# A change to a kernel

A Trainium2 kernel in raw Bass. Each change is traced through the code before it is run; then its result is given, and at the end why.

## The inputs

From the reference program:

~~~python
D_MODEL = 1024
BATCH = 1
SEQ = 256
DEPTH = 2
D_MLSTM = D_MODEL
N_MLSTM_HEADS = 4
MLSTM_HEAD_DIM = D_MLSTM // N_MLSTM_HEADS
D_CONV = D_MODEL
N_CONV_GROUPS = 8
D_MIX = D_MLSTM + D_CONV
D_IN_PROJ = 2 * D_MLSTM + 2 * D_CONV
MLSTM_CONV_K = 4
CONFORMER_CONV_K = 31
CHUNK = 128
D_FF = 4 * D_MODEL
N_ADA = 6
EPS = 1e-6
DEPTH_2 = 1
MEM_LEN = 256
RMS_EPS = 1e-6
NEG_INF = -1e30
FORCE = 1e6
POOL_WINDOWS = (2, 4, 8, 16)
POOL_GROUPS = len(POOL_WINDOWS)
POOL_GROUP_DIM = D_MODEL // 8
POOL_WIDTH = POOL_GROUPS * POOL_GROUP_DIM
NSA_HEADS = 16
NSA_KV_HEADS = 4
NSA_GROUP = NSA_HEADS // NSA_KV_HEADS
HEAD_DIM = 64
NSA_WIDTH = NSA_HEADS * HEAD_DIM
KV_WIDTH = NSA_KV_HEADS * HEAD_DIM
CMP_LEN = 32
CMP_STRIDE = 16
SEL_BLOCK = 64
N_SELECT = 16
WINDOW = 512
NSA_Q_BLOCK = 64
X_HEADS = 4
X_HEAD_DIM = 128
X_WIDTH = X_HEADS * X_HEAD_DIM
N_BUCKETS = 32
MAX_DISTANCE = 128
PEER_HEADS = 8
N_KEYS = 128
N_EXPERTS = N_KEYS * N_KEYS
PEER_QDIM = 256
PEER_HALF = PEER_QDIM // 2
def setup_inputs(seed=0):
    out = dict(first_inputs(seed))
    for name, value in second_inputs(seed + 1).items():
        if name != "x":
            out[name + "_2"] = value
    return out
def setup_inputs(seed=0):
    import zlib
    import numpy as np
    out = dict(_drawn_inputs(seed))
    spreads = {}
    factors = {'b_conv_m': 5.224,
     'g_mh': 3.716,
     'b_dw': 3.966,
     'g_cn': 2.967,
     'b_cn': 8.0,
     'pe_k_2': 64.0,
     'g_mem_2': 8.0,
     'g_ffn_2': 5.874,
     'rel_bias_2': 3.061,
     'pool_scale_2': 3.895}
    for name, (base, spread) in spreads.items():
        noise = np.random.default_rng([zlib.crc32(name.encode()), seed]).standard_normal(out[name].shape)
        drawn = base * np.exp(spread * noise) if base else spread * noise
        out[name] = __import__('jax').numpy.asarray(drawn.astype(out[name].dtype))
    for name, factor in factors.items():
        out[name] = (out[name] * factor).astype(out[name].dtype)
    return out
~~~

## The kernel

This version passes the check below. Parts that the changes do not touch are left out, as marked.

~~~python
from contextlib import ExitStack
import concourse.bass as bass
import numpy as np
from concourse import mybir
ALU = mybir.AluOpType
ACT = mybir.ActivationFunctionType
AX = mybir.AxisListType
F32 = mybir.dt.float32
U32 = mybir.dt.uint32
P = 128
T = 256
D = 1024
CT = D // P
DEPTH = 2
# ... lines 15 to 21 left out
SLOT = 2048
RING = 4
ADA_TILES = 48
ADA_FIRST = 16
# ... lines 26 to 29 left out
B_ADA, G_PRE_MIX, G_PRE_MLP, G_POST_MIX, G_POST_MLP = 0, 48, 56, 64, 72
# ... lines 31 to 33 left out
NH, G, R, HD = 16, 4, 4, 64
N_BUCKETS = 32
CMP_LEN, CMP_STRIDE = 32, 16
NCMP = (T - CMP_LEN) // CMP_STRIDE + 1
# ... lines 38 to 40 left out
PH, TOPK = 8, 16
NBUF = 12
NDIAG = 8
BATCH = 2
LAG = 2
SLOTS = 2 * PH * TOPK
SINGLES = SLOTS - 8
# ... lines 48 to 58 stand in the diff
FILL = [["pool0", "pool1"], ["gm0", "gm1"], ["gm2", "gm3"], ["gm4", "gm5"], ["gm6", "gm7"], ["gm8", "gm9"],
        ["mix", "gm10", "gm11"], ["pool_out0", "pool_out1"], ["nsa_out0", "nsa_out1"], ["nsa_out2", "nsa_out3"]]
def weight_jobs():
    jobs = []
    for l in range(DEPTH):
# ... lines 64 to 73 left out
        for j in range(16):
            jobs.append(("w_ff2", l, j))
        jobs.append(("memv1", 2, 1) if l else ("memk1", 2, 0))
    for j in ("kcmp", "vcmp", "q0", "q1", "q2", "q3", "ksel", "vsel", "kwin", "vwin", "qx0", "qx1"):
# ... lines 78 to 84 stand in the diff
    if name in ("w_in", "w_ff1"):
        return a[name][l][:, 256 * j:256 * j + 256]
    if name == "w_out":
        return a[name][l][:, P * j:P * j + P]
    if name == "w_ff2":
        return a[name][l][2048 * (j % 2):2048 * (j % 2) + 2048, P * (j // 2):P * (j // 2) + P]
    if name in ("q0", "q1", "q2", "q3"):
        starts = [512 + 256 * int(name[1]) + HD * (r + 2 * hf) for r in range(2) for hf in range(2)]
        return np.concatenate([a["w_in_2"][0][:, c:c + HD] for c in starts], axis=1)
    parts = ("kcmp", "vcmp", "ksel", "vsel", "kwin", "vwin")
    if name in parts:
        c = KV0 + 256 * parts.index(name)
        return a["w_in_2"][0][:, c:c + 256]
    base = name.rstrip("0123456789")
    j = int(name[len(base):])
    if base in ("pool", "qx", "gm"):
        c = {"pool": 0, "qx": QX0, "gm": GM0}[base] + 256 * j
        return a["w_in_2"][0][:, c:c + 256]
    if base in ("memk", "memv"):
        c = 512 * (base == "memv") + 256 * j
        return a["w_mem_kv_2"][0][:, c:c + 256]
    if base in ("pool_out", "x_out"):
        return a[f"w_{base}_2"][0][:, 512 * j:512 * j + 512]
    w = {"nsa_out": "w_nsa_out_2", "peer_q": "w_peer_q_2"}[base]
    return a[w][0][:, 256 * j:256 * j + 256]
def by_partition(w):
    k, n = w.shape
    return w.reshape(k // P, P, n).transpose(1, 0, 2).reshape(P, k // P * n)
def lay_out(a):
# ... lines 114 to 131 left out
    for m, w in enumerate(cmp):
        for lo in (0, HD):
            out["wcmp"][m, lo:lo + HD, :, lo:lo + HD] = w
# ... lines 135 to 140 stand in the diff
    for n in ("c", "b_gates", "mem_2", "rel_bias_2", "g_ffn_2", "g_final_2"):
        out[n] = a[n]
# ... lines 143 to 160 left out
def build_program(nc, a, out):
    ctx = ExitStack()
    with ctx:
        def sb(name, shape, dt=F32):
            return ctx.enter_context(nc.sbuf_tensor(name, shape, dt))
# ... lines 166 to 169 left out
        region = sb("region", [P, 32768])
        at = 0
# ... lines 172 to 183 left out
        def piece(lo, n):
            return region[:, lo:lo + n]
        gm = piece(0, 6144).rearrange("p (c t) -> p c t", t=T)
# ... lines 187 to 190 left out
        merged = piece(10240, 2048).rearrange("p (c t) -> p c t", t=T)
        q2T = piece(12288, 2048).rearrange("p (c t) -> p c t", t=T)
        cmpT = piece(14336, 1024).rearrange("p (m c t) -> p m c t", m=2, t=T)
        oxT = piece(14336, 1024).rearrange("p (c t) -> p c t", t=T)
# ... lines 195 to 210 left out
        s_sb = piece(0, 4096).rearrange("p (b c t) -> p b c t", b=PH, t=P)
        h_tok = piece(8192, 2048).rearrange("p (s d) -> p s d", s=2)
        x_tok = xT[:, :, :].rearrange("p c t -> p (c t)").rearrange("p (s d) -> p s d", s=2)
# ... lines 214 to 222 stand in the diff
        row_square = tmp[:, 2:4, :].rearrange("p c t -> p (c t)")
        aside = sb("aside", [P, SLOT + D])
        memT = aside[:, 0:SLOT].rearrange("p (c t) -> p c t", t=T)
# ... lines 226 to 232 left out
        def small_piece(lo, n, rows=P):
            return small[0:rows, lo:lo + n]
        first = sb("first", [P, 2080])
# ... lines 236 to 292 left out
        half = small_piece(256, 64).bitcast(U32).rearrange("p (c k) -> p c k", c=2)
        half_f = small_piece(320, 64).rearrange("p (c k) -> p c k", c=2)
        part = small_piece(384, 64).rearrange("p (c k) -> p c k", c=2)
        ids = small_piece(448, 256).bitcast(U32)
        half_ids = small_piece(1472, 4).bitcast(U32)
        gate = small_piece(704, 256).rearrange("p (u k) -> p u k", k=TOPK)
        gsum = sb("gsum", [P, 2 * PH])
        v_mean = gsum[:, 8:16]
        dots = small_piece(960, 256).rearrange("p (u k) -> p u k", k=TOPK)
        wgt = small_piece(1216, 256).rearrange("p (u k) -> p u k", k=TOPK)
        query_late = [aside[:, 0:SLOT], first[:, 0:SLOT], small_piece(1536, SLOT)]
        iota16 = sb("iota16", [P, TOPK])
        bias_dram = nc.dram_tensor("bias_dram", (P, NH, 512), F32, kind="Internal").ap()
        pj = [ctx.enter_context(nc.psum_tensor(f"pj{i}", [P, 2, T], F32)) for i in range(2)]
# ... lines 307 to 309 left out
        def sem(name):
            if name not in sems:
                sems[name] = ctx.enter_context(nc.semaphore(name))
            return sems[name]
        ring_full = [sem(f"ring_full{i}") for i in range(RING)]
        jobs = weight_jobs()
        job_at = {j: n for n, j in enumerate(jobs)}
# ... lines 317 to 320 left out
        MERGE_BANKS, GATE_BANK, banks = [], None, 60 * DEPTH + 1
# ... lines 322 to 324 left out
        GATE_BANK = banks
        banks += 1
        for (g, s), names in zip(UNITS, FILL):
            for k, name in enumerate(names):
# ... lines 329 to 331 left out
                elif name[:7] == "nsa_out":
                    MERGE_BANKS.append(banks % 2)
                    banks += 1
                else:
                    banks += 2 if name == "mix" else 1
# ... lines 337 to 343 stand in the diff
            sp.dma_start(c_act, a["c"].partition_broadcast(P)).then_inc(sem("c_in"), 16)
            n = 0
# ... lines 346 to 371 left out
            for n, (name, l, j) in enumerate(jobs):
                if n >= RING:
                    sp.wait_ge(sem("slot_used"), n - RING + 1)
# ... lines 375 to 377 left out
                elif name == "gm0":
                    sp.dma_start(query_late[0], a["query_late"][0]).then_inc(sem("late_in"), 16)
# ... lines 380 to 386 stand in the diff
            sp.wait_ge(sem("scores_kept"), len(UNITS))
            sp.dma_start(g_fin, a["g_final_2"].partition_broadcast(P)).then_inc(sem("late_in"), 16)
            sp.wait_ge(sem("u_used"), SLOTS)
            for n, (s, lo, hi) in enumerate(((0, 0, D), (1, 0, 512), (1, 512, D))):
                sp.wait_ge(sem("out_ready"), n + 1)
                sp.dma_start(out[0, P * s:P * s + P, lo:hi], h_tok[:, s, lo:hi]).then_inc(sem("out_done"), 16)
            sp.wait_ge(sem("out_done"), 48)
        @block.gpsimd
        def _(pool):
# ... lines 396 to 446 left out
            for s in range(2):
                n = P * (s + 1)
                src = bass.AP(tensor=bias_dram.tensor, offset=255 - P * s, ap=[[NH * 512 - 1, P], [512, NH], [1, n]])
                pool.dma_start(bias[s], src).then_inc(sem("toeplitz_in"), 16)
# ... lines 451 to 458 left out
            for j in range(3):
# ... lines 460 to 465 stand in the diff
                if n == 0 or n == 8:
# ... lines 467 to 474 stand in the diff
                    pool.wait_ge(sem("sums_open"), 2)
                if n >= NBUF:
                    pool.wait_ge(sem("v_used"), n - NBUF + 1)
                if n >= SLOTS - 2:
                    break
                nc.gpsimd.indirect_dma_start(
                    out=uv[n % NBUF], out_offset=None, in_=a["peer_uv"],
                    in_offset=bass.IndirectOffsetOnAxis(ap=ids[:, n:n + 1], axis=0)).then_inc(sem(f"uv_row{n % NBUF}"), 16)
            halves = a["peer_uv"].rearrange("n (h d) -> (n h) d", h=2)
            pool.wait_ge(sem("ids_ready"), 2 * PH + 2)
            for hf in range(2):
                for n in range(SLOTS - 2, SLOTS):
                    pool.wait_ge(sem("v_used"), n - NBUF + (3 if hf else 1))
                    i = 2 * hf + n % 2
                    nc.gpsimd.indirect_dma_start(
                        out=uv[n % NBUF][:, D * hf:D * hf + D], out_offset=None, in_=halves,
                        in_offset=bass.IndirectOffsetOnAxis(ap=half_ids[:, i:i + 1], axis=0)).then_inc(sem(f"uv_row{n % NBUF + 2 * hf}"), 16)
        @block.tensor
        def _(pe):
            bank = 0
            emptied = {"proj_drained": 0, "merge_drained": 0}
            emptied_at = []
            def take_bank(by="proj_drained", other=False):
                nonlocal bank
                if bank >= 2 and not other:
                    pe.wait_ge(sem(emptied_at[bank - 2][0]), emptied_at[bank - 2][1])
                emptied[by] += 1
                emptied_at.append((by, emptied[by]))
                bank += 1
                return pj[(bank - 1) % 2]
# ... lines 505 to 524 left out
            def norm_pair(n):
                name, half = (("memk0", 1), ("memk1", 0), ("memv1", 0), ("memv1", 1))[n]
# ... lines 527 to 546 left out
                    i.then_inc(sem("slot_used"), 1)
# ... lines 548 to 567 left out
                    i.then_inc(sem("slot_used"), 1)
            def wide(name, l, js, first_wait=None):
                if first_wait is not None:
                    banks = [take_bank(), take_bank()]
# ... lines 572 to 578 left out
                                i.then_inc(sem("slot_used"), 1)
# ... lines 580 to 584 left out
            def wide_first(js):
                banks = [take_bank(), take_bank()]
# ... lines 587 to 591 left out
                        i.then_inc(sem("slot_used"), 1)
# ... lines 593 to 599 left out
            for l in range(DEPTH):
# ... lines 601 to 752 left out
                        i.then_inc(sem("slot_used"), 1)
# ... lines 754 to 769 left out
                for c in range(CT):
                    at = 2 * (c % 4) + c // 4
# ... lines 772 to 798 left out
                    i.then_inc(sem("slot_used"), 1)
# ... lines 800 to 802 left out
            def columns(name, src, by="proj_drained", k_tiles=CT, tiles=(0, 1), last=True):
                w = second_slot(name).rearrange("p (k n) -> p k n", k=k_tiles)
                b = take_bank(by)
                for n, m in enumerate(tiles):
                    for k in range(k_tiles):
                        i = nc.tensor.matmul(b[:, n, :], w[:, k, P * m:P * m + P], src[:, k, :], start=(k == 0), stop=(k == k_tiles - 1))
                if last:
                    i.then_inc(sem("slot_used"), 1)
                else:
                    i.then_inc(sem("half_slot"), 1)
# ... lines 813 to 818 left out
                i.then_inc(sem("slot_used"), 1)
# ... lines 820 to 826 left out
                        i.then_inc(sem("slot_used"), 1)
# ... lines 828 to 833 left out
                i.then_inc(sem("slot_used"), 1)
# ... lines 835 to 847 left out
            for m in range(2):
                for k in range(CT):
                    i = nc.tensor.matmul(pair[0][:, m, :], w[:, k, P * m:P * m + P], hT[:, k, :], start=(k == 0), stop=(k == CT - 1))
                    if m and k == CT - 1:
                        i.then_inc(sem("slot_used"), 1)
                    i = nc.tensor.matmul(pair[1][:, 0, 48 * m:48 * m + 48], hT[:, k, P * m:P * m + P], wgn[:, k, :], start=(k == 0), stop=(k == CT - 1))
                if m == 0:
                    pe.wait_ge(sem("cmp_kept"), 1)
                    for n in range(2):
                        lo, hi = 32 * n, 32 * n + 2 * NCMP
# ... lines 858 to 860 left out
            def scores(u):
# ... lines 862 to 864 left out
                if g == "x":
                    for h in range(XH):
                        i = nc.tensor.matmul(st[:, h, :], qxT[:, h, P * s:P * s + P], kxT[:, h, :], start=True, stop=True)
                    i.then_inc(sem("scores2_made"), 1)
# ... lines 869 to 875 left out
                compressed(0).then_inc(sem("scores2_made"), 1)
# ... lines 877 to 881 left out
                pe.wait_ge(sem("scores2_made"), 2 * u + 1)
                compressed(HD).then_inc(sem("scores2_made"), 1)
# ... lines 884 to 886 left out
            columns("qx1", hT)
            pe.wait_ge(sem("cmp_kept"), 2)
            for g in range(2):
# ... lines 890 to 900 stand in the diff
                spare = ms[1].rearrange("p a t -> p (a t)")
                pe.wait_ge(sem("probs_ready"), u + 1)
# ... lines 903 to 935 left out
            def fill(name):
# ... lines 937 to 944 left out
                elif name[:8] == "pool_out":
                    pe.wait_ge(sem("mix_kept"), 1)
                    columns(name, poolT, by="merge_drained", k_tiles=4, last=False)
                    columns(name, poolT, by="merge_drained", k_tiles=4, tiles=(2, 3))
                elif name[:7] == "nsa_out":
                    pe.wait_ge(sem("o_kept"), 2 * G)
                    columns(name, oT, by="merge_drained")
                else:
                    columns(name, hT)
            for u in range(len(UNITS)):
                if u + 1 < len(UNITS):
                    scores(u + 1)
                fill(FILL[u][0])
# ... lines 958 to 982 stand in the diff
                for hf in range(2):
                    i = nc.tensor.matmul(acc[:, s, 512 * hf:512 * hf + 512], ident[:, :], x_tok[:, s, 512 * hf:512 * hf + 512], start=True, stop=False)
                i.then_inc(sem("sums_open"), 1)
            def to_channels(s):
                for hf in range(2):
                    pe.wait_ge(sem("tok_ready"), 3 * s + hf + 1)
                    b = take_bank().rearrange("p a t -> p (a t)")
                    for c in range(4):
# ... lines 991 to 997 stand in the diff
                    pe.wait_ge(sem("sub_scores_kept"), h)
                for s in tiles:
# ... lines 1000 to 1012 left out
            def peer_query(j, part):
                nonlocal query_bank
                late = j - (PH - 3)
                if late < 0:
                    w = second_slot(f"peer_q{j}").rearrange("p (k n) -> p k n", k=CT)
                else:
                    pe.wait_ge(sem("late_in"), 64)
                    w = query_late[late].rearrange("p (k n) -> p k n", k=CT)
                if part == 0:
                    query_bank = take_bank()
                m, k0 = part // 2, 4 * (part % 2)
                for k in range(k0, k0 + 4):
                    i = nc.tensor.matmul(query_bank[:, m, :], w[:, k, P * m:P * m + P], hT[:, k, :], start=(k == 0), stop=(k == CT - 1))
# ... lines 1026 to 1039 stand in the diff
            open_sums(1)
            pe.wait_ge(sem("sub_scores_kept"), 1)
            sub_scores(0, (1,))
# ... lines 1043 to 1051 stand in the diff
                    pe.wait_ge(sem(f"uv_row{m % NBUF + 2}"), 16 * (m // NBUF + 1))
                for hf in range(2):
                    i = nc.tensor.matmul(acc[:, u % 2, 512 * hf:512 * hf + 512], diag[:, m % NDIAG, :], uv[m % NBUF][:, D + 512 * hf:D + 512 * hf + 512],
# ... lines 1055 to 1059 left out
        def _(act):
            steps = 0
            def link(i):
                nonlocal steps
                steps += 1
                i.then_inc(sem("act_step"), 1)
                act.wait_ge(sem("act_step"), steps)
# ... lines 1067 to 1070 left out
            def std_x():
# ... lines 1072 to 1074 left out
                nc.scalar.activation(x_inv, x_pos, ACT.Sqrt, bias=eps_col[:, 0:1], scale=1.0 / D).then_inc(sem("x_std"), 1)
            def norm_pair(n):
                act.wait_ge(sem("sums_kept"), n + 1)
                nc.scalar.activation(y_inv, y_sum, ACT.Sqrt, bias=eps_col[:, 0:1], scale=1.0 / D).then_inc(sem("y_std"), 1)
# ... lines 1079 to 1096 left out
                    act.wait_ge(sem("slot_used"), job_at[job] + 1)
# ... lines 1098 to 1111 left out
            def drain_y(l, which, c, job, other=None):
                nonlocal bank
                n = 2 * l + which - 2
                act.wait_ge(sem("slot_used"), job_at[job] + 1)
                src = (other or pj[bank % 2])[:, 0, :]
# ... lines 1117 to 1126 left out
            def keep_mem(name, half, src):
                act.wait_ge(sem("slot_used"), job_at[(name, 2, half)] + 1)
                j = int(name[4:])
                dst = kxT[:, 2 * j + half, :] if name[:4] == "memk" else vx[:, half, 256 * j:256 * j + 256]
# ... lines 1131 to 1230 left out
                    act.wait_ge(sem("slot_used"), job_at[("w_ff1", l, j)] + 1)
# ... lines 1232 to 1241 left out
            def drain2(dst, name, func=ACT.Copy, shape=None):
                nonlocal bank
                act.wait_ge(sem("slot_used"), job_at[(name, 2, 0)] + 1)
                src = pj[bank_of()][:, :, :]
                if shape:
                    src = src.rearrange("p a t -> p (a t)")
                bank += 1
                return nc.scalar.activation(dst, src, func).then_inc(sem("proj_drained"), 1)
            merged_banks = 0
# ... lines 1251 to 1254 left out
                act.wait_ge(sem("slot_used"), job_at[(name, 2, 0)] + 1)
# ... lines 1256 to 1332 left out
            for u, (g, s) in enumerate(UNITS):
# ... lines 1334 to 1336 left out
                if g != "x":
                    turned += 1
                    act.wait_ge(sem("turned"), turned)
                    nc.scalar.copy(pcmpT[0:nb, :, :].rearrange("p r t -> p (r t)"), spare[0:nb, :]).then_inc(sem("spare_kept"), 1)
                for m in range(1 if g == "x" else 2):
                    for j in range(2 if g == "x" else s + 1):
                        turned += 1
                        act.wait_ge(sem("turned"), turned)
                        dst = probsT[:, m, j].rearrange("p r t -> p (r t)")
                        if g == "x" and j == 0:
                            nc.scalar.copy(dst, spare).then_inc(sem("spare_kept"), 1)
                            continue
                        nc.scalar.copy(dst, pj[bank_of()][:, :, :].rearrange("p a t -> p (a t)")).then_inc(sem("proj_drained"), 1)
# ... lines 1350 to 1361 left out
                else:
                    i = nc.scalar.copy(oT[:, 2 * g:2 * g + 2, P * s:P * s + P], o[:, 0, :].rearrange("p (a t) -> p a t", a=2))
                i.then_inc(sem("proj_drained"), 1)
# ... lines 1365 to 1371 stand in the diff
                nonlocal bank
                act.wait_ge(sem("slot_used"), job_at[("peer_q1", 2, 0)] + j)
                nc.scalar.copy(qpT[:, 2 * j:2 * j + 2, :], pj[bank_of()][:, :, :]).then_inc(sem("qp_kept"), 1)
# ... lines 1375 to 1377 left out
            def keep_scores(j):
                act.wait_ge(sem("sub_scores"), j + 2)
                nc.scalar.copy(s_sb[:, j].rearrange("p c t -> p (c t)"), ms[j % 2][:, :, :].rearrange("p a t -> p (a t)")).then_inc(sem("sub_scores_kept"), 1)
# ... lines 1381 to 1385 left out
            def weigh(g):
                first, size = GROUPS[g]
                u, k = divmod(first, TOPK)
                act.wait_ge(sem("u_used"), first + size)
                nc.scalar.activation(wgt[:, u, k:k + size], dots[:, u, k:k + size], ACT.Gelu, scale=row_inv[:, u % 2:u % 2 + 1]).then_inc(sem("gelu_done"), 1)
            def diagonals(g):
                first, size = GROUPS[g]
                act.wait_ge(sem("wgt_ready"), g + 1)
                for m in range(first, first + size):
                    u, k = divmod(m, TOPK)
# ... lines 1396 to 1403 stand in the diff
                    act.wait_ge(sem("tok_turned"), 2 * s + hf + 1)
                    nc.scalar.copy(hT[:, 4 * hf:4 * hf + 4, P * s:P * s + P], pj[bank_of()][:, :, :].rearrange("p a t -> p (a t)").rearrange("p (c t) -> p c t", t=P)).then_inc(sem("hp_ready"), 1)
# ... lines 1406 to 1409 left out
                link(nc.scalar.activation(row_square, acc[:, s, 0:512], ACT.Square, accum_out=mstat[:, 0, s:s + 1]))
                link(nc.scalar.activation(mstat[:, 1, s:s + 1], mstat[:, 1, s:s + 1], ACT.Identity, bias=eps_col[:, 0:1], scale=1.0 / D))
# ... lines 1412 to 1426 stand in the diff
                act.wait_ge(sem("v_used"), (2 * PH - 1 + s) * TOPK)
                link(nc.scalar.activation(h_tok[:, s, :], acc[:, s, :], ACT.Square, accum_out=mstat[:, 0, s:s + 1]))
                nc.scalar.activation(mstat[:, 1, s:s + 1], mstat[:, 0, s:s + 1], ACT.Sqrt, bias=eps_col[:, 0:1], scale=1.0 / D).then_inc(sem("row_std"), 1)
            for u in range(2 * PH):
                if u:
                    gate_exp(u)
# ... lines 1433 to 1443 stand in the diff
                    if u == 2 * PH - 1 and (first + size) % TOPK == 6:
                        final_std(0)
            nc.scalar.activation(gsum[:, 0:1], eps_col[:, :], ACT.Sqrt)
# ... lines 1447 to 1452 left out
            nc.scalar.activation(mstat[:, 1, 1:2], mstat[:, 0, 1:2], ACT.Sqrt, bias=mstat[:, 1, 0:1], scale=1.0 / D).then_inc(sem("row_std"), 1)
        @block.vector
        def _(dve):
            steps = 0
            invs = 0
            def count(i):
                nonlocal steps
                steps += 1
                i.then_inc(sem("dve_step"), 1)
                return steps
            def link(i):
                dve.wait_ge(sem("dve_step"), count(i))
# ... lines 1465 to 1502 left out
                        dve.wait_ge(sem("dve_step"), made)
# ... lines 1504 to 1524 left out
                    dve.wait_ge(sem("dve_step"), scaled[c])
# ... lines 1526 to 1530 left out
            last = {}
# ... lines 1532 to 1537 left out
                        dve.wait_ge(sem("dve_step"), last[c])
# ... lines 1539 to 1559 left out
            def ada_tile(w, at=None):
                nonlocal ada_at
                at = ada_at if at is None else at
# ... lines 1563 to 1573 left out
            def ada_chunks(count_):
                first = (ada_at - ADA_FIRST) // 2
# ... lines 1576 to 1582 left out
            def modulation(l, first, last_col, kinds):
                dve.wait_ge(sem("ada_used"), ADA_TILES * l + last_col)
                link(nc.vector.tensor_tensor(modc[:, l, first:last_col], mod_sum[:, ADA_TILES * l + first:ADA_TILES * l + last_col], pc[:, l, B_ADA + first:B_ADA + last_col], ALU.add))
                for n in kinds:
                    src, g, one = ((8, G_PRE_MIX, 1.0), (32, G_PRE_MLP, 1.0), (16, G_POST_MIX, 0.0), (40, G_POST_MLP, 0.0))[n]
# ... lines 1588 to 1652 left out
                    dve.wait_ge(sem("dve_step"), scaled[b])
# ... lines 1654 to 1691 left out
            for m in range(2):
                for g in range(2):
                    for hf in range(2):
                        src = cmpT[:, m, g, 16 * hf:16 * hf + 16 * NCMP].rearrange("p (c i) -> p c i", i=16)
# ... lines 1696 to 1713 left out
            def merge(job, tiles, branch, how):
                nonlocal merge_jobs
                sm, v, b = job
                dve.wait_ge(sem(sm), v)
                src = pj[b][:, :, :]
                g = gm[:, CT * branch + tiles:CT * branch + tiles + 2, :]
                dst = merged[:, tiles:tiles + 2, :]
                if how == "first":
                    i = nc.vector.tensor_tensor(dst, src, g, ALU.mult)
                    return i.then_inc(sem("merge_drained"), 1)
                link(nc.vector.tensor_tensor(g, src, g, ALU.mult))
                nc.vector.tensor_tensor(dst, dst, g, ALU.add).then_inc(sem("merge_drained"), 1)
# ... lines 1726 to 1729 left out
                dve.wait_ge(sem("scores2_made"), min(2 * u + 2, 2 * G + u + 1))
# ... lines 1731 to 1768 left out
            def pool_windows():
# ... lines 1770 to 1772 left out
                src = poolT
                for k in range(4):
                    sh, dst = 1 << k, win[k % 2]
                    nc.vector.tensor_copy(dst[:, k:4, 0:sh], src[:, k:4, 0:sh])
                    link(nc.vector.tensor_tensor(dst[:, k:4, sh:T], src[:, k:4, sh:T], src[:, k:4, 0:T - sh], ALU.add))
                    src = dst
# ... lines 1779 to 1793 left out
            for u in range(len(UNITS)):
# ... lines 1795 to 1797 left out
                    scaled_scores(u + 1)
                if u == 1:
# ... lines 1800 to 1814 stand in the diff
                    lo = 512 * hf
                    nc.vector.tensor_tensor(h_tok[:, s, lo:lo + 512], acc[:, s, lo:lo + 512], g_ffn[:, lo:lo + 512], ALU.mult).then_inc(sem("tok_ready"), 1)
            def invert_row(s):
                dve.wait_ge(sem("row_std"), 2 * s + 2)
                nc.vector.reciprocal(row_inv[:, s:s + 1], mstat[:, 1, s:s + 1]).then_inc(sem("tok_ready"), 1)
# ... lines 1820 to 1830 left out
            def ids_of(u, at, n, wide=TOPK):
                h, t = divmod(u, 2)
                tf = top_f[:, 2 * t:2 * t + 2, 0:wide]
                lo, hi = TOPK * t + at, TOPK * t + at + n
                nc.vector.tensor_single_scalar(half[:, 0, lo:hi], pos[:, t, at:at + n], 4 if wide == TOPK else 3, ALU.logical_shift_right)
                link(nc.vector.tensor_single_scalar(half[:, 1, lo:hi], pos[:, t, at:at + n], wide - 1, ALU.bitwise_and))
                link(nc.vector.tensor_copy(half_f[:, :, lo:hi], half[:, :, lo:hi]))
                e = eq[:, 512 * t:512 * t + 2 * wide * n].rearrange("p (q k j) -> p q k j", q=2, j=wide)
                for q in range(2):
                    i = nc.vector.tensor_tensor(e[:, q], half_f[:, q, lo:hi].unsqueeze(2).broadcast_to([P, n, wide]),
                                                iota16[:, 0:wide].unsqueeze(1).broadcast_to([P, n, wide]), ALU.is_equal)
                link(i)
                link(nc.vector.tensor_tensor(e, e, tf.unsqueeze(2).broadcast_to([P, 2, n, wide]), ALU.mult))
                link(nc.vector.tensor_reduce(part[:, :, lo:hi], e, AX.X, ALU.add))
                nc.vector.scalar_tensor_tensor(ids[:, TOPK * u + at:TOPK * u + at + n], part[:, 0, lo:hi], float(P), part[:, 1, lo:hi],
                                               ALU.mult, ALU.add).then_inc(sem("ids_ready"), 1)
            def retrieve_ids(u):
# ... lines 1848 to 1850 left out
                if u == 2 * PH - 1:
                    dve.wait_ge(sem("ids_ready"), 2 * PH + 1)
                    link(nc.vector.tensor_scalar(half_ids[:, 0:2], ids[:, SLOTS - 2:SLOTS], 2.0, None, ALU.mult))
                    nc.vector.tensor_scalar(half_ids[:, 2:4], half_ids[:, 0:2], 1.0, None, ALU.add).then_inc(sem("ids_ready"), 1)
# ... lines 1855 to 1872 left out
            link(nc.vector.tensor_tensor(grid.rearrange("p (i j) -> p i j", i=8), top_v[:, 0, 0:8].unsqueeze(2).broadcast_to([P, 8, 8]),
                                         top_v[:, 1, 0:8].unsqueeze(1).broadcast_to([P, 8, 8]), ALU.add))
            nc.vector.tensor_copy(top_f[:, 0:2, 0:8], top_i[:, 0:2, 0:8])
# ... lines 1876 to 1881 stand in the diff
            for c in range(2):
                i = nc.vector.max(top_v[:, c, 8:16], s_sb[:, 0, c, :])
# ... lines 1884 to 1889 left out
            link(nc.vector.match_replace(cand[:, 0, :], best[:, 0, 0:8], cand[:, 0, :], -3.0e38))
            link(nc.vector.max(best[:, 0, 8:16], cand[:, 0, :]))
# ... lines 1892 to 1926 stand in the diff
            final_norm(1)
def kernel(**inputs):
# ... lines 1929 to 1949 left out
~~~

## The check

Each version is built for the chip and then run in the instruction-level simulator with its race detector on. The run must end, and the outputs must be finite and agree with the reference within bounds. A version can fail by a data race, a semaphore race, a deadlock, NaN or inf, wrong values, a read of memory that it has not written, or a refusal by the build. The simulator fills memory that was never written with NaN and refuses most reads of bytes that still belong to an earlier tile.

## Change 1, to the kernel above

~~~diff
--- before.py
+++ after.py
@@ -48,11 +48,15 @@
 GROUPS = [(m, BATCH) for m in range(0, SINGLES, BATCH)] + [(m, 1) for m in range(SINGLES, SLOTS)]
 WEIGHED = {n: [] for n in range(SLOTS)}
 for g, (m, size) in enumerate(GROUPS):
-    WEIGHED[m + size - 1 + (LAG if m + LAG < SINGLES else 1 if m < SINGLES + 2 else 0)].append((g, m, size))
+    if not 0 < m < 6:
+        WEIGHED[m + size - 1 + (LAG if 0 < m and m + LAG < SINGLES else 4 if m == 0 else 1 if m < SINGLES + 2 else 0)].append((g, m, size))
 AHEAD = 2
-QUERY_AT = {h: 2 * TOPK * (h - AHEAD) + (8 if h > AHEAD else 20) if h >= AHEAD else 0 for h in range(1, PH)}
-SCORES_AT = {h: QUERY_AT[h] + (10 if h >= AHEAD else 6) for h in range(1, PH)}
-RETRIEVED = {u: [TOPK * (u - AHEAD) + k for k in (3, 7, 11)] for u in range(4, 2 * PH)} | {1: [4, 5, 6], 2: [13, 15, 17], 3: [22, 26, 30]}
+QUERY_AT = {h: 2 * TOPK * (h - AHEAD) + (8 if h > AHEAD else 20) if h >= AHEAD else 6 for h in range(1, PH)}
+QUERY_STEPS = {h: [QUERY_AT[h] + k for k in ((0, 1, 2, 3) if h >= AHEAD else (0, 0, 3, 6))] for h in range(1, PH)}
+SCORES_AT = {h: QUERY_AT[h] + (10 if h >= AHEAD else 9) for h in range(1, PH)}
+QUERY_KEPT = {h: QUERY_AT[h] + (6 if h >= AHEAD else 8) for h in range(1, PH)}
+OPENING, AT_ONCE = 6, (1, 2)
+RETRIEVED = {u: [TOPK * (u - AHEAD) + k for k in (3, 7, 11)] for u in range(4, 2 * PH)} | {1: [OPENING] * 3, 2: [17, 19, 20], 3: [22, 26, 30]}
 WIDE = 48
 G_MIX2, G_MEM2, POOL_SC2 = 0, 8, 16
 UNITS = [(g, s) for g in range(G) for s in range(2)] + [("x", 0), ("x", 1)]
@@ -78,7 +82,6 @@
         jobs.append((j, 2, 0))
     for names in FILL:
         jobs += [(j, 2, 0) for j in names if j != "mix"]
-    jobs += [(f"x_out{j}", 2, 0) for j in range(2)]
     jobs += [(f"peer_q{j}", 2, 0) for j in range(1, PH - 3)]
     return jobs
 def job_columns(a, name, l, j):
@@ -135,6 +138,7 @@
     out["wpg"] = a["w_pool_grp_2"][0].transpose(1, 0, 2)
     out["sub_cols"] = a["peer_sub_keys_2"][0].transpose(3, 0, 1, 2).reshape(P, 2 * PH, P)
     out["w_o"] = np.stack([by_partition(a["w_o_2"][0][:, 256 * j:256 * j + 256]) for j in range(4)])
+    out["x_out"] = np.stack([by_partition(job_columns(a, f"x_out{j}", 2, 0)) for j in range(2)])
     out["query0"] = by_partition(job_columns(a, "peer_q0", 2, 0))
     out["query_late"] = np.stack([by_partition(job_columns(a, f"peer_q{j}", 2, 0)) for j in range(PH - 3, PH)])
     out["peer_uv"] = np.concatenate([a["peer_u_2"][0], a["peer_v_2"][0]], axis=1)
@@ -214,9 +218,10 @@
         w_q0 = piece(26624, 2048).rearrange("p (k n) -> p k n", k=CT)
         g_ffn = tmp[:, 4:8, :].rearrange("p c t -> p (c t)")
         w_o = [piece(lo, SLOT).rearrange("p (k n) -> p k n", k=CT) for lo in (28672, 12288, 20480, 24576)]
-        uv = [piece(lo, 2 * D) for lo in (4096, 6144, 14336, 16384, 18432, 22528, 12288, 20480, 24576, 10240, 26624)]
+        uv = [piece(lo, 2 * D) for lo in (18432, 22528, 6144, 14336, 16384, 4096, 12288, 20480, 24576, 10240, 26624)]
         uv += [xT[:, :, :].rearrange("p c t -> p (c t)")]
-        FREE = 6
+        w_x_out = [piece(lo, SLOT).rearrange("p (k n) -> p k n", k=4) for lo in (6144, 15360)]
+        X_FREE, GM_FREE, W_O_FREE = 2, 5, 6
         eq = piece(28672, 1024)
         diag = piece(29696, 1024).rearrange("p (b q) -> p b q", b=NDIAG)
         cand = tmp[:, 0:2, :]
@@ -337,7 +342,7 @@
                 if k == 0:
                     banks += 1 if g == "x" else 2 * (s + 1)
             banks += 1
-        MERGE_BANKS += [(banks + k) % 2 for k in range(4)]
+        X_BANK = banks
         block = ctx.enter_context(nc.Block())
         @block.sync
         def _(sp):
@@ -380,7 +385,7 @@
                 elif name == "gm2":
                     sp.wait_ge(sem("x_ready"), 2 * DEPTH * CT)
                     sp.dma_start(query_late[1], a["query_late"][1]).then_inc(sem("late_in"), 16)
-                elif name == "x_out1":
+                elif name == "nsa_out3":
                     sp.wait_ge(sem("scores_kept"), 2 * G)
                     sp.wait_ge(sem("mix_kept"), 1)
                     sp.dma_start(query_late[2], a["query_late"][2]).then_inc(sem("late_in"), 16)
@@ -460,6 +465,9 @@
                 pool.dma_start(w_o[j], a["w_o"][j].rearrange("p (k n) -> p k n", k=CT)).then_inc(sem("w_o_in"), 16)
             pool.dma_start(w_q0, a["query0"].rearrange("p (k n) -> p k n", k=CT)).then_inc(sem("retrieval_in"), 16)
             pool.dma_start(subT, a["sub_cols"]).then_inc(sem("retrieval_in"), 16)
+            pool.wait_ge(sem("scores2_made"), 2 * G + len(UNITS))
+            for j in range(2):
+                pool.dma_start(w_x_out[j], a["x_out"][j].rearrange("p (k n) -> p k n", k=4)).then_inc(sem("retrieval_in"), 16)
             pool.wait_ge(sem("turned_kept"), 10)
             pool.dma_start(w_o[3], a["w_o"][3].rearrange("p (k n) -> p k n", k=CT)).then_inc(sem("w_o_in"), 16)
             for n in range(2 * PH * TOPK):
@@ -467,8 +475,12 @@
                     pool.wait_ge(sem("ids_ready"), n // 8 + 1)
                 elif n % TOPK == 0:
                     pool.wait_ge(sem("ids_ready"), n // TOPK + 2)
-                if n == FREE:
-                    pool.wait_ge(sem("acc_made"), 2)
+                if n == X_FREE:
+                    pool.wait_ge(sem("half_slot"), 6)
+                elif n == GM_FREE:
+                    pool.wait_ge(sem("merge_drained"), 12)
+                elif n in (W_O_FREE, W_O_FREE + 1, W_O_FREE + 2):
+                    pool.wait_ge(sem("acc_made"), n - W_O_FREE + 3)
                 elif n == NBUF - 2:
                     pool.wait_ge(sem("query0_made"), 2)
                 elif n == NBUF - 1:
@@ -890,11 +902,12 @@
                 i = nc.tensor.transpose(ms[1][0:NCMP, 1, P * g:P * g + P], cmpv[:, g, :], ident[:, :])
             i.then_inc(sem("cmp_made"), 1)
             acc = st.rearrange("p c t -> p (c t)").rearrange("p (s d) -> p s d", s=2)
-            def turn_residual(s):
+            def turn_residual(s, lo=0, hi=CT):
                 pe.wait_ge(sem("scores_kept"), 8 + 2 * (1 - s))
-                for c in range(CT):
+                for c in range(lo, hi):
                     i = nc.tensor.matmul(acc[:, s, P * c:P * c + P], xT[:, c, P * s:P * s + P], ident[:, :], start=(c % 4 == 0), stop=False)
-                i.then_inc(sem("x_turned"), 1)
+                if hi == CT:
+                    i.then_inc(sem("x_turned"), 1)
             def turn(u):
                 g, s = UNITS[u]
                 pb = probs[u % 2]
@@ -958,25 +971,27 @@
                 turn(u)
                 for name in FILL[u][1:]:
                     fill(name)
-                if u == 8:
-                    turn_residual(1)
                 values(u)
             turn_residual(0)
             pe.wait_ge(sem("o_kept"), len(UNITS))
-            for j in range(2):
-                columns(f"x_out{j}", oxT, by="merge_drained", k_tiles=4, last=False)
-                columns(f"x_out{j}", oxT, by="merge_drained", k_tiles=4, tiles=(2, 3))
-            mixed_out = 0
-            def mix_out(s, count):
-                nonlocal mixed_out
-                for n in range(mixed_out, mixed_out + count):
-                    j, k = divmod(n % (4 * CT), CT)
-                    if n in (0, 4, 6):
-                        pe.wait_ge(sem("merge_drained"), {0: 10, 4: 11, 6: 12}[n])
-                    i = nc.tensor.matmul(acc[:, s, 256 * j:256 * j + 256], merged[:, k, P * s:P * s + P], w_o[j][:, k, :], start=False, stop=(j % 2 == 1 and k == CT - 1))
-                    if k == CT - 1 and j == 3:
-                        i.then_inc(sem("acc_made"), 1)
-                mixed_out += count
+            pe.wait_ge(sem("retrieval_in"), 64)
+            def x_out(s):
+                for j in range(2):
+                    b = take_bank("merge_drained").rearrange("p a t -> p (a t)")
+                    for m in range(4):
+                        for k in range(4):
+                            i = nc.tensor.matmul(b[:, P * m:P * m + P], w_x_out[j][:, k, P * m:P * m + P], oxT[:, k, P * s:P * s + P], start=(k == 0), stop=(k == 3))
+                    i.then_inc(sem("half_slot"), 1)
+            x_out(0)
+            def mix_out(s):
+                for half in range(2):
+                    pe.wait_ge(sem("merge_drained"), 9 + 2 * s + half)
+                    for j in range(4):
+                        for k in range(4 * half, 4 * half + 4):
+                            i = nc.tensor.matmul(acc[:, s, 256 * j:256 * j + 256], merged[:, k, P * s:P * s + P], w_o[j][:, k, :],
+                                                 start=False, stop=(j % 2 == 1 and k == CT - 1))
+                        if half and (s or j == 3):
+                            i.then_inc(sem("acc_made"), 1)
             def open_sums(s):
                 pe.wait_ge(sem("tok_ready"), 3 * s + 2)
                 pe.wait_ge(sem("x_tok_kept"), s + 1)
@@ -991,7 +1006,7 @@
                         i = nc.tensor.transpose(b[:, P * c:P * c + P], h_tok[:, s, 512 * hf + P * c:512 * hf + P * c + P], ident[:, :])
                     i.then_inc(sem("tok_turned"), 1)
                     if s == 0 and hf == 0:
-                        mix_out(1, 1)
+                        turn_residual(1, 2, 4)
             def sub_scores(h, tiles=(0, 1)):
                 pe.wait_ge(sem("qp_kept"), h + 1 + tiles[-1] if h == 0 else h + 2)
                 if h >= 2:
@@ -1026,14 +1041,15 @@
                 if part == 3:
                     i.then_inc(sem("slot_used"), 1)
             pe.wait_ge(sem("w_o_in"), 64)
-            mix_out(0, 4 * CT)
-            pe.wait_ge(sem("retrieval_in"), 32)
-            mix_out(1, 2)
+            mix_out(0)
+            turn_residual(1, 0, 2)
             to_channels(0)
             first_query(0)
-            mix_out(1, 1)
+            turn_residual(1, 4, 6)
             sub_scores(0, (0,))
-            mix_out(1, 4 * CT - 4)
+            turn_residual(1, 6, CT)
+            x_out(1)
+            mix_out(1)
             open_sums(0)
             to_channels(1)
             first_query(1)
@@ -1043,9 +1059,10 @@
             for m in range(2 * PH * TOPK):
                 u, k = divmod(m, TOPK)
                 for head in range(1, PH):
-                    if 0 <= m - QUERY_AT[head] < 4:
-                        peer_query(head, m - QUERY_AT[head])
-                    elif m == SCORES_AT[head]:
+                    for part, at in enumerate(QUERY_STEPS[head]):
+                        if m == at:
+                            peer_query(head, part)
+                    if m == SCORES_AT[head]:
                         sub_scores(head)
                 pe.wait_ge(sem("diag_ready"), m + 1)
                 if m >= SLOTS - 2:
@@ -1365,7 +1382,7 @@
                 bank += 1
                 act.wait_ge(sem("proj_drained"), bank)
                 act.sem_inc(sem("o_kept"), 1)
-            merged_banks += 4
+            merged_banks += 2
             nc.scalar.activation(warm[:, :], eps_col[:, :], ACT.Sqrt)
             acc = st.rearrange("p c t -> p (c t)").rearrange("p (s d) -> p s d", s=2)
             def keep_query(j):
@@ -1396,8 +1413,11 @@
                     if m >= NDIAG:
                         act.wait_ge(sem("v_used"), m - NDIAG + 1)
                     nc.scalar.activation(diag[:, m % NDIAG, :], ident[:, :], ACT.Copy, scale=wgt[:, u, k:k + 1]).then_inc(sem("diag_ready"), 1)
+            def keep_rows(s):
+                act.wait_ge(sem("x_turned"), 2)
+                nc.scalar.copy(x_tok[:, s, :], acc[:, s, :]).then_inc(sem("x_tok_kept"), 1)
             for s in range(2):
-                act.wait_ge(sem("acc_made"), s + 1)
+                act.wait_ge(sem("acc_made"), 1 + 4 * s)
                 link(nc.scalar.activation(row_square, acc[:, s, 512:D], ACT.Square, accum_out=mstat[:, 1, s:s + 1]))
                 act.sem_inc(sem("row_std"), 1)
                 for hf in range(2):
@@ -1412,15 +1432,17 @@
                 nc.scalar.activation(mstat[:, 1, s:s + 1], mstat[:, 0, s:s + 1], ACT.Sqrt, bias=mstat[:, 1, s:s + 1], scale=1.0 / D).then_inc(sem("row_std"), 1)
                 if s:
                     gate_exp(0)
-                act.wait_ge(sem("x_turned"), 2)
-                nc.scalar.copy(x_tok[:, s, :], acc[:, s, :]).then_inc(sem("x_tok_kept"), 1)
                 if s:
+                    keep_rows(1)
                     weigh(0)
                 act.wait_ge(sem("query0_made"), s + 1)
                 nc.scalar.copy(qpT[:, 0:2, P * s:P * s + P], pj[bank_of()][:, :, 0:P]).then_inc(sem("qp_kept"), 1)
                 act.wait_ge(sem("qp_kept"), s + 1)
                 act.sem_inc(sem("proj_drained"), 1)
                 bank += 1
+                if s == 0:
+                    keep_rows(0)
+                    merged_banks += 2
             act.wait_ge(sem("sub_scores"), 2)
             nc.scalar.copy(s_sb[:, 0, 2:4, :], ms[0][:, 1, :].rearrange("p (q t) -> p q t", q=2)).then_inc(sem("sub_scores_kept"), 1)
             def final_std(s):
@@ -1433,11 +1455,14 @@
                 for g, (first, size) in enumerate(GROUPS):
                     if first // TOPK != u:
                         continue
-                    if g:
+                    if g and g not in AT_ONCE:
                         weigh(g)
                     diagonals(g)
+                    if g == 0:
+                        for early in AT_ONCE:
+                            weigh(early)
                     for head in range(1, PH):
-                        if first + size == QUERY_AT[head] + 6:
+                        if first + size == QUERY_KEPT[head]:
                             keep_query(head)
                         elif first + size == (SCORES_AT[head] + 2) // 2 * 2:
                             keep_scores(head)
@@ -1800,15 +1825,20 @@
                     pool_windows()
                 for name in FILL[u][1:]:
                     merge_fill(name)
-            for j in range(2):
-                for k in range(2):
-                    done = ("half_slot", 2 + j + 1, MERGE_BANKS[8 + 2 * j + k]) if k == 0 else ("slot_used", job_at[(f"x_out{j}", 2, 0)] + 1, MERGE_BANKS[8 + 2 * j + k])
-                    merge(done, 4 * j + 2 * k, 2, "more")
-            dve.wait_ge(sem("merge_drained"), 12)
+            def merge_x(s, j):
+                dve.wait_ge(sem("half_slot"), 2 + 2 * s + j + 1)
+                src = pj[(X_BANK + 5 * s + j) % 2].rearrange("p a t -> p (a t)").rearrange("p (m t) -> p m t", t=P)
+                g = gm[:, 2 * CT + 4 * j:2 * CT + 4 * j + 4, P * s:P * s + P]
+                dst = merged[:, 4 * j:4 * j + 4, P * s:P * s + P]
+                link(nc.vector.tensor_tensor(g, src, g, ALU.mult))
+                nc.vector.tensor_tensor(dst, dst, g, ALU.add).then_inc(sem("merge_drained"), 1)
+            merge_x(0, 0)
+            merge_x(0, 1)
+            dve.wait_ge(sem("merge_drained"), 10)
             acc = st.rearrange("p c t -> p (c t)").rearrange("p (s d) -> p s d", s=2)
             dve.wait_ge(sem("g_ffn_in"), 16)
             def norm_tokens(s):
-                dve.wait_ge(sem("acc_made"), s + 1)
+                dve.wait_ge(sem("acc_made"), 1 + 4 * s)
                 for hf in range(2):
                     if hf:
                         dve.wait_ge(sem("row_std"), 2 * s + 1)
@@ -1876,6 +1906,7 @@
             link(nc.vector.max(best[:, 0, 0:8], grid))
             link(nc.vector.max_index(pos[:, 0, 0:8], best[:, 0, 0:8], grid))
             ids_of(0, 0, 8, 8)
+            merge_x(1, 0)
             for c in range(2):
                 i = nc.vector.match_replace(s_sb[:, 0, c, :], top_v[:, c, 0:8], scores0[:, c, :], -3.0e38)
             link_to(i, "sub_scores_kept", 1)
@@ -1892,35 +1923,44 @@
             link(nc.vector.max_index(pos[:, 0, 8:16], best[:, 0, 8:16], cand[:, 0, :]))
             gate_of(0)
             ids_of(0, 8, 8)
+            merge_x(1, 1)
             invert_row(0)
-            norm_tokens(1)
             def final_norm(s):
                 dve.wait_ge(sem("row_std"), s + 5)
                 link(nc.vector.reciprocal(mstat[:, 1, s:s + 1], mstat[:, 1, s:s + 1]))
                 for lo, hi in ((0, D),) if s == 0 else ((0, 512), (512, D)):
                     nc.vector.scalar_tensor_tensor(h_tok[:, s, lo:hi], acc[:, s, lo:hi], mstat[:, 1, s:s + 1], g_fin[:, lo:hi], ALU.mult, ALU.mult).then_inc(sem("out_ready"), 1)
+            def dot(n):
+                u, k = divmod(n, TOPK)
+                dve.wait_ge(sem(f"uv_row{n % NBUF}"), 16 * (n // NBUF + 1))
+                row = uv[n % NBUF][:, 0:D]
+                nc.vector.tensor_tensor_reduce(row, row, h_tok[:, u % 2, :], 1.0, 0.0, ALU.mult, ALU.add, dots[:, u, k:k + 1]).then_inc(sem("u_used"), 1)
+            def weights_of(g):
+                first, size = GROUPS[g]
+                u, k = divmod(first, TOPK)
+                dve.wait_ge(sem("gelu_done"), g + 1)
+                if k == 0:
+                    link(nc.vector.reciprocal(gsum[:, u:u + 1], gsum[:, u:u + 1]))
+                nc.vector.scalar_tensor_tensor(wgt[:, u, k:k + size], wgt[:, u, k:k + size], gsum[:, u:u + 1], gate[:, u, k:k + size],
+                                               ALU.mult, ALU.mult).then_inc(sem("wgt_ready"), 1)
             for n in range(SLOTS):
-                if n == 1:
+                if n == 4:
+                    norm_tokens(1)
                     invert_row(1)
                 for coming in range(1, 2 * PH):
                     tops, pairs, numbers = RETRIEVED[coming]
                     if n == tops:
                         retrieve_tops(coming)
-                    elif n == pairs:
+                        if n == OPENING:
+                            for g in AT_ONCE:
+                                weights_of(g)
+                    if n == pairs:
                         retrieve_pairs(coming)
-                    elif n == numbers:
+                    if n == numbers:
                         retrieve_ids(coming)
-                u, k = divmod(n, TOPK)
-                dve.wait_ge(sem(f"uv_row{n % NBUF}"), 16 * (n // NBUF + 1))
-                row = uv[n % NBUF][:, 0:D]
-                nc.vector.tensor_tensor_reduce(row, row, h_tok[:, u % 2, :], 1.0, 0.0, ALU.mult, ALU.add, dots[:, u, k:k + 1]).then_inc(sem("u_used"), 1)
+                dot(n)
                 for g, first, size in WEIGHED[n]:
-                    u, k = divmod(first, TOPK)
-                    dve.wait_ge(sem("gelu_done"), g + 1)
-                    if k == 0:
-                        link(nc.vector.reciprocal(gsum[:, u:u + 1], gsum[:, u:u + 1]))
-                    nc.vector.scalar_tensor_tensor(wgt[:, u, k:k + size], wgt[:, u, k:k + size], gsum[:, u:u + 1], gate[:, u, k:k + size],
-                                                   ALU.mult, ALU.mult).then_inc(sem("wgt_ready"), 1)
+                    weights_of(g)
                 if n == SLOTS - TOPK + 11:
                     dve.wait_ge(sem("late_in"), 64)
                     final_norm(0)
~~~

### Trace

1. Hunks in order.
 - GROUPS/WEIGHED/QUERY_AT/QUERY_STEPS/SCORES_AT/QUERY_KEPT/RETRIEVED: the retrieval timetable.
 - `jobs` and `lay_out`: `x_out` leaves the ring and becomes a stacked input.
 - Buffers: `uv` reordered, `w_x_out` at 6144 and 15360, and new constants `X_FREE, GM_FREE, W_O_FREE`.
 - `X_BANK` replaces four MERGE_BANKS entries.
 - SP: `query_late[2]` is triggered by `nsa_out3`.
 - Pool: two more `retrieval_in` loads, and new waits at n = 2, 5, 6, 7, 8.
 - PE: `turn_residual` in slices, `x_out(s)`, `mix_out(s)`, `QUERY_STEPS`.
 - ACT: `acc_made` thresholds 1 and 5, `keep_rows`, `AT_ONCE`, `QUERY_KEPT`.
 - DVE: `merge_x`, `norm_tokens(1)` moved to n = 4, `dot` and `weights_of`.

2. Semaphore totals. Before the x branch, `merge_drained` reaches 8: two pool_out jobs give two each and four nsa_out jobs give one each. `merge_x(0,0)`, `(0,1)`, `(1,0)`, `(1,1)` make 9, 10, 11, 12. `mix_out` waits for `9 + 2 * s + half`, which is 9, 10, 11, 12. `half_slot` has 2 from pool_out and 4 from `x_out`; `merge_x` waits for 3, 4, 5, 6. `retrieval_in` has w_q0, subT and two w_x_out loads, 64 in all, matching `wait_ge(..., 64)`. `acc_made`: s=0 gives 1 (j == 3 only), s=1 gives 2, 3, 4, 5. All agree.

3. PSUM banks. Is `X_BANK + 5 * s + j` right? `x_out(0)` takes X_BANK and X_BANK+1, `to_channels(0)` takes +2 and +3, `first_query(0)` takes +4, and `x_out(1)` takes +5 and +6. The formula gives 0, 1, 5, 6, so it matches.

4. `uv` reuse. uv[2] (6144..8192), uv[3] (14336..16384) and uv[4] (16384..18432) overlap `w_x_out` and `oxT`. The pool waits for `half_slot` 6 at n = 2, after the last read of both. uv[5] (4096..6144) is gm branch 2, and n = 5 waits for `merge_drained` 12. uv[6..8] are w_o[1], w_o[2], w_o[3], with waits for acc_made 3, 4, 5 at n = 6, 7, 8, each after that block's last matmul. Closed. The earlier holders of 6144 and 15360 are in lines left out. The new loads wait for `scores2_made` 18 (8 units of 2, plus 2), but whether that covers every old reader cannot be decided here.

5. Sliced residual. `turn_residual(1, ...)` runs c = 0..1, 2..3, 4..5, 6..7. `start` is set at c = 0 and c = 4, each the first matmul in its 512-column bank, so a start clears no live sums; the Trainium skill's PSUM page gives the cleared zone as the whole bank on the written quadrants. `x_turned` rises on the last slice. `keep_rows(0)` overwrites xT only after `x_turned` 2. The PE reaches that slice after `sub_scores(0, (0,))`, which needs `qp_kept` 1, and ACT raises that before `keep_rows(0)`. No cycle.

6. w_o[0] occupies 28672..30720, and `eq = piece(28672, 1024)` shares its first half. The removed order issued `mix_out(1, 2)`, then 1, then 1 (j = 0, k = 0..3, columns 28672..29696) before `sub_scores(0, (0,))`. Now `mix_out(1)` reads w_o[0] k = 0..3 after `merge_drained` 11. That comes from `merge_x(1, 0)`, which DVE runs after `ids_of(0, 0, 8, 8)`. That call writes `eq[:, 0:128]`, which is 28672..28800, the first 128 columns of `w_o[0][:, 0, :]`. The linked writes precede the increment, so this is ordered and no race. acc[:, 1, 0:128] is then summed with key numbers in place of weights. This is a certain value fault, if the run reaches a comparison.

7. Opening of the expert loop. g = 0 (m = 0) lands in WEIGHED[0+1+4 = 5]. m = 2 and 4 are skipped and served by `AT_ONCE` at n = 6. ACT runs `weigh(0)` (u_used 2), `diagonals(0)` (wgt_ready 1, posted at n = 5), then `weigh(1)` and `weigh(2)` (u_used 4 and 6). Six dots exist before n = 6, so `weights_of(1)` and `(2)` can pass. `norm_tokens(1)` at n = 4 waits for acc_made 5, which the PE reaches once merge_drained is 12, already posted. Dots 0..3 use only h_tok[:, 0]. Closed.

8. Head 1's timetable. QUERY_AT[1] = 6, QUERY_STEPS[1] = [6, 6, 9, 12], SCORES_AT[1] = 15, QUERY_KEPT[1] = 14. `keep_scores(1)` runs when `first + size == (15 + 2) // 2 * 2` = 16, which is group g = 7 (m = 14, 15), after `diagonals(7)`. RETRIEVED[2] = [17, 19, 20]. By `h, t = divmod(u, 2)`, coming = 2 is head 1, tile 0.

9. When can `diagonals(7)` run? It waits for `wgt_ready` 8. Group 7 sits in WEIGHED[14 + 1 + 2] = WEIGHED[17]. Postings: g3 at n = 9, g4 at 11, g5 at 13, g6 at 15, g7 at 17. In trip n = 17, DVE calls `retrieve_tops(2)` first, then `dot(17)`, then `weights_of(7)`. Head 1's scores must exist at the start of that trip.

10. Could the scores come sooner? The PE calls `sub_scores(1)` at m = 15, after its in-order `wait_ge(sem("diag_ready"), 15)` at m = 14. diag_ready 15 is posted by `diagonals(7)`, so even the matmuls need `wgt_ready` 8. The cycle is: DVE at n = 17 waits for head 1's kept scores; ACT's `keep_scores(1)` waits for PE and `wgt_ready` 8; `wgt_ready` 8 comes later in DVE's own trip 17.

11. Does the old schedule show the same tie? Formerly SCORES_AT[1] = 6, kept at 8, group m = 6 weighted at n = 9, tops at 13. Head 2 has SCORES_AT 30, kept at 32, m = 30 weighted at 33, tops at 35. Both leave the weights before the tops; only the new 17 against 17 does not.

12. The wait in `retrieve_tops` lies in lines left out. Its data for head 1 is produced only through the chain of step 10, so a wait there hangs, and its absence would read scores not yet made. The passing code, with tops on another engine's copy, needs such a wait.

13. Ranking: the w_o[0] overwrite of step 6 happens earlier but is silent and ordered, seen only in a final comparison. The run is forecast to stop at n = 17, where DVE, ACT and PE wait on one another, before any output leaves. The forecast is a deadlock, with wrong values as the alternative.

Verdict before the run: it deadlocks (chance of passing: 3 in 100).

### Result

The version failed with a data race.

~~~text
RaceCondition: Single-core race (core 0)
WRITE(region) without proper synchronization with prior op READ(region) which is PE instruction #3379, but this WRITE is only synchronized with PE instructions through #3362.
Prior Instruction I-5683 :  PE Matmult wait:S[merge_drained]>=11 out=[dt.float32@st_set+1024:[[2048, 128], [1, 256]]] in=[dt.float32@region_set+28672:[[32768, 128], [1, 256]], dt.float32@region_set+10368:[[32768, 128], [1, 128]]] start_tensor_calc=False stop_tensor_calc=False tile_size=(128, 128) tile_position=(0, 0) 
Current Instruction I-11166 : DVE TensorTensor wait:S[dve_step]>=746 out=[dt.float32@region_set+28672:[[32768, 128], [1, 128]]] in=[dt.float32@small_set+328:[[3584, 128], [1, 8], [0, 16]], dt.float32@iota16_set:[[16, 128], [0, 8], [1, 16]]] op=AluOpType.is_equal 
~~~

## Trying a fix

Step 6 names the overlap: `eq` and `w_o[0]` share 28672. PE #3379 is `mix_out(1)`, merged 10240+128; the DVE write, reading `half_f` 320+8, is `ids_of(0, 8, 8)`. Head 0, tile 0 needs scratch outside `w_o[0]`. Steps 9 and 10 give the second fault mended: tops at 17.

~~~diff
--- before.py
+++ after.py
@@ -57,5 +57,5 @@
 QUERY_KEPT = {h: QUERY_AT[h] + (6 if h >= AHEAD else 8) for h in range(1, PH)}
 OPENING, AT_ONCE = 6, (1, 2)
-RETRIEVED = {u: [TOPK * (u - AHEAD) + k for k in (3, 7, 11)] for u in range(4, 2 * PH)} | {1: [OPENING] * 3, 2: [17, 19, 20], 3: [22, 26, 30]}
+RETRIEVED = {u: [TOPK * (u - AHEAD) + k for k in (3, 7, 11)] for u in range(4, 2 * PH)} | {1: [OPENING] * 3, 2: [18, 19, 20], 3: [22, 26, 30]}
 WIDE = 48
 G_MIX2, G_MEM2, POOL_SC2 = 0, 8, 16
@@ -224,4 +224,5 @@
         X_FREE, GM_FREE, W_O_FREE = 2, 5, 6
         eq = piece(28672, 1024)
+        opening_eq = piece(3584, 512)
         diag = piece(29696, 1024).rearrange("p (b q) -> p b q", b=NDIAG)
         cand = tmp[:, 0:2, :]
@@ -1866,5 +1867,6 @@
                 link(nc.vector.tensor_single_scalar(half[:, 1, lo:hi], pos[:, t, at:at + n], wide - 1, ALU.bitwise_and))
                 link(nc.vector.tensor_copy(half_f[:, :, lo:hi], half[:, :, lo:hi]))
-                e = eq[:, 512 * t:512 * t + 2 * wide * n].rearrange("p (q k j) -> p q k j", q=2, j=wide)
+                scratch = eq if u else opening_eq
+                e = scratch[:, 512 * t:512 * t + 2 * wide * n].rearrange("p (q k j) -> p q k j", q=2, j=wide)
                 for q in range(2):
                     i = nc.vector.tensor_tensor(e[:, q], half_f[:, q, lo:hi].unsqueeze(2).broadcast_to([P, n, wide]),
~~~

Columns 3584 to 4096 held `gm` tiles 14 and 15, whose merges end before `merge_drained` 10, and become `s_sb[:, 7]` only much later. Both early `ids_of` calls fit in 256 of them, so `w_o[0]` stays whole. Later calls on `eq` follow `acc_made` 5. Tops at 18 follow the eighth `wgt_ready`, which opens the cycle. A left-out alias in those columns, or an old reader of 6144 or 15360, remains a risk. Chance of passing: 66 in 100.

The patched version passed the check.

The run confirms that the patched version passes the check; it was not run on a chip. The patch cures the race: both early `ids_of` calls leave the weights whole, and no wait is added. It gives up one trip of lead for unit 2's tops. The move from 17 to 18 was not tested alone, and calling 17 a "second fault" rests on a left-out wait in `retrieve_tops`, so it is likely, not proven.

## Why change 1 failed

A scratch buffer may share bytes with an operand only if each scratch write is ordered after the operand's last read, or before the operand is loaded. After `merge_x(1, 0)` posts 11, nothing orders the PE's reads of `w_o[0]` against the scratch writes of DVE's next `ids_of` call; a `dve_step` wait orders DVE only with itself. Before the change, s = 1's matmuls for j = 0, k = 0..3 (2 + 1 + 1) stood before `sub_scores(0, (0,))`, whose scores feed `ids_of`.

The second, likely fault has its own rule: an engine may not wait for data whose chain needs an increment that the same engine posts only after that wait.

The race is a real hazard on a chip (not run): by the Trainium skill's architecture overview, engines run independently and unsynchronised access to the same memory is a hazard. Whether the write strikes before the first matmul has read k = 0 depends on timing. The ordered overwrite by `ids_of(0, 0, 8, 8)` spoils `acc[:, 1, 0:128]` either way.

The trace in hindsight. Step 6 found the right overlap but followed only `ids_of(0, 0, 8, 8)` and concluded "this is ordered and no race". That holds for that call, whose overwrite would give wrong values. The step missed a second writer before `mix_out(1)` ends: the diff prints `ids_of(0, 8, 8)` directly above `merge_x(1, 1)`.

Step 13 repeated the error by calling the overwrite "silent and ordered, seen only in a final comparison". It then ranked a hang at n = 17 first, although the racing write precedes the loop over n.

Steps 8 to 10 recount correctly: `weights_of(7)` falls in trip 17 after `retrieve_tops(2)`, and head 1's scores need `wgt_ready` 8. That second fault is likely real, but no run reached it: the first run stopped at the race, and the patched version has the tops at 18, after those weights.

To carry over. When a change delays a buffer's last read past a point where another engine reuses its bytes as scratch, list every call that writes the scratch. Check that each is ordered after the reader's last read, including the calls issued after the increment that releases the reader.
